# Moving the value transposes to the head of each step's gram chain, into the other PSUM pair, with one merged evacuation

A Trainium2 kernel in raw Bass, reviewed for correctness before it was run.

## The reference

~~~python
import jax, jax.numpy as jnp
from jax import lax
import numpy as np
D_MODEL = 1024
BATCH = 1
SEQ = 2048
DEPTH = 1
CHUNK = 64
CONV_WIDTH = 3
D_CONV = D_MODEL
HEAD_DIM = 64
N_HEADS = D_MODEL // HEAD_DIM
D_RWKV = N_HEADS * HEAD_DIM
DECAY_RANK = 64
AAA_RANK = 64
VMIX_RANK = 32
GATE_RANK = 128
N_EXPERTS = 32
N_GROUPS = 8
EXPERTS_PER_GROUP = N_EXPERTS // N_GROUPS
TOP_K = 2
D_EXPERT = 512
M_BLK = 128
NORM_EPS = 1e-6
LN_X_EPS = 64e-5
N_PLAIN = 3 * D_CONV + 2 * D_MODEL
N_SHIFT = 3 * D_RWKV + DECAY_RANK + AAA_RANK + GATE_RANK
N_IN = N_PLAIN + N_SHIFT
kernel_name = 'hybrid_conv_rwkv7_grouped_moe_trunk'
def rms_norm(x, gain):
    x32 = x.astype(jnp.float32)
    y = x32 * lax.rsqrt(jnp.mean(x32 * x32, axis=-1, keepdims=True) + NORM_EPS)
    return (y * gain.astype(jnp.float32)).astype(x.dtype)
def token_shift(p):
    return jnp.pad(p, ((0, 0), (1, 0), (0, 0)))[:, :-1]
def causal_dwconv(u, w):
    s = u.shape[1]
    up = jnp.pad(u, ((0, 0), (CONV_WIDTH - 1, 0), (0, 0)))
    return sum(up[:, j:j + s] * w[j] for j in range(CONV_WIDTH))
def wkv7(r, decay, k, v, kk, a):
    bn, s = r.shape[0], r.shape[1]
    nc = s // CHUNK
    def to_chunks(t):
        return t.reshape(bn, nc, CHUNK, N_HEADS, HEAD_DIM).transpose(1, 2, 0, 3, 4)
    xs = (to_chunks(r), to_chunks(decay), to_chunks(k), to_chunks(v), to_chunks(kk), to_chunks(a))
    def step(state, inp):
        r_t, w_t, k_t, v_t, kk_t, a_t = inp
        sa = jnp.einsum('bhvk,bhk->bhv', state, kk_t)
        state = (state * w_t[:, :, None, :]
                 - sa[..., None] * (kk_t * a_t)[:, :, None, :]
                 + v_t[..., None] * k_t[:, :, None, :])
        y = jnp.einsum('bhvk,bhk->bhv', state, r_t)
        return state, y
    def chunk_step(state, chunk_inp):
        return lax.scan(step, state, chunk_inp)
    s0 = jnp.zeros((bn, N_HEADS, HEAD_DIM, HEAD_DIM), jnp.float32)
    _, y = lax.scan(chunk_step, s0, xs)
    return y.transpose(2, 0, 1, 3, 4).reshape(bn, s, N_HEADS, HEAD_DIM)
def heads(t):
    return t.reshape(t.shape[0], t.shape[1], N_HEADS, HEAD_DIM)
def token_mixer(h, v_first, w_in, token_mu, conv_w, w0, decay_up, a0, aaa_up, gate_up,
                k_k, k_a, r_k, ln_x_w, ln_x_b, vmix, w_out):
    bn, s, _ = h.shape
    p = h @ w_in
    plain, rw = p[..., :N_PLAIN], p[..., N_PLAIN:]
    rw = rw + (token_shift(rw) - rw) * token_mu
    cb, cc, ch, ga, gb = jnp.split(plain, [D_CONV, 2 * D_CONV, 3 * D_CONV, 3 * D_CONV + D_MODEL], axis=-1)
    y_conv = cb * causal_dwconv(cc * ch, conv_w)
    r, k, v, wd, ad, gd = jnp.split(
        rw, [D_RWKV, 2 * D_RWKV, 3 * D_RWKV, 3 * D_RWKV + DECAY_RANK, 3 * D_RWKV + DECAY_RANK + AAA_RANK], axis=-1)
    w_log = -jax.nn.softplus(-(w0 + jnp.tanh(wd) @ decay_up).astype(jnp.float32)) - 0.5
    decay = jnp.exp(-jnp.exp(w_log))
    a = jax.nn.sigmoid(a0 + ad @ aaa_up)
    g = jax.nn.sigmoid(gd) @ gate_up
    if vmix is None:
        v_first = v
    else:
        vmix_down, vmix_up, v0 = vmix
        v = v + (v_first - v) * jax.nn.sigmoid(v0 + (h @ vmix_down) @ vmix_up)
    kk = heads(k * k_k).astype(jnp.float32)
    kk = kk / jnp.maximum(jnp.sqrt(jnp.sum(kk * kk, axis=-1, keepdims=True)), 1e-12)
    k = k * (1.0 + (a - 1.0) * k_a)
    r_h = heads(r).astype(jnp.float32)
    k_h = heads(k).astype(jnp.float32)
    v_h = heads(v).astype(jnp.float32)
    a_h = heads(a).astype(jnp.float32)
    y = wkv7(r_h, heads(decay), k_h, v_h, kk, a_h)
    mu = jnp.mean(y, axis=-1, keepdims=True)
    var = jnp.mean(jnp.square(y - mu), axis=-1, keepdims=True)
    yn = ((y - mu) * lax.rsqrt(var + LN_X_EPS)).reshape(bn, s, D_RWKV)
    yn = yn * ln_x_w.astype(jnp.float32) + ln_x_b.astype(jnp.float32)
    bonus = jnp.sum(r_h * k_h * r_k.astype(jnp.float32), axis=-1, keepdims=True) * v_h
    y_rwkv = ((yn + bonus.reshape(bn, s, D_RWKV)) * g.astype(jnp.float32)).astype(h.dtype)
    merged = jax.nn.sigmoid(ga) * y_conv + jax.nn.sigmoid(gb) * y_rwkv
    return merged @ w_out, v_first
def moe(h, w_router, router_bias, w_e_in, w_e_out):
    bn, s, d = h.shape
    hf = h.reshape(bn * s, d)
    t = hf.shape[0]
    n_assign = t * TOP_K
    aff = jax.nn.sigmoid((hf @ w_router).astype(jnp.float32))
    sel = (aff + router_bias.astype(jnp.float32)).reshape(t, N_GROUPS, EXPERTS_PER_GROUP)
    gscore = jnp.sum(lax.top_k(sel, TOP_K)[0], axis=-1)
    gsel = jnp.argmax(gscore, axis=-1).astype(jnp.int32)
    cand = jnp.take_along_axis(sel, gsel[:, None, None], axis=1)[:, 0]
    _, local = lax.top_k(cand, TOP_K)
    eidx = gsel[:, None] * EXPERTS_PER_GROUP + local
    wts = jnp.take_along_axis(aff, eidx, axis=-1)
    wts = wts / jnp.sum(wts, axis=-1, keepdims=True)
    flat_e = eidx.reshape(n_assign)
    order = jnp.argsort(flat_e)
    sorted_e = flat_e[order]
    tok = order // TOP_K
    sizes = jnp.bincount(flat_e, length=N_EXPERTS)
    padded = (sizes + M_BLK - 1) // M_BLK * M_BLK
    pad_end = jnp.cumsum(padded)
    pad_start = pad_end - padded
    start = jnp.cumsum(sizes) - sizes
    dest = pad_start[sorted_e] + jnp.arange(n_assign) - start[sorted_e]
    n_rows = n_assign + N_EXPERTS * M_BLK
    n_blocks = n_rows // M_BLK
    buf = jnp.zeros((n_rows, d), h.dtype).at[dest].set(hf[tok])
    blk_e = jnp.minimum(jnp.searchsorted(pad_end, jnp.arange(n_blocks) * M_BLK, side='right'), N_EXPERTS - 1)
    def expert_block(args):
        xb, e = args
        gate, up = jnp.split(xb @ w_e_in[e], 2, axis=-1)
        return (jax.nn.silu(gate) * up) @ w_e_out[e]
    yb = lax.map(expert_block, (buf.reshape(n_blocks, M_BLK, d), blk_e))
    ye = yb.reshape(n_rows, d)[dest] * wts.reshape(n_assign)[order][:, None].astype(h.dtype)
    return jnp.zeros_like(hf).at[tok].add(ye).reshape(bn, s, d)
def setup_inputs(seed: int = 0) -> dict:
    key = jax.random.key(seed)
    ks = jax.random.split(key, 32)
    f32 = jnp.float32
    nrm = lambda k, shape, scale: jax.random.normal(k, shape, f32) * scale
    inv = lambda n: float(n) ** -0.5
    return {
        'x': nrm(ks[0], (BATCH, SEQ, D_MODEL), 1.0),
        'c': nrm(ks[1], (BATCH, D_MODEL), 1.0),
        'w_ada': nrm(ks[2], (DEPTH, D_MODEL, 6 * D_MODEL), 0.5 * inv(D_MODEL)),
        'b_ada': nrm(ks[3], (DEPTH, 6 * D_MODEL), 0.01),
        'norm1_gain': 1.0 + nrm(ks[4], (DEPTH, D_MODEL), 0.05),
        'norm2_gain': 1.0 + nrm(ks[5], (DEPTH, D_MODEL), 0.05),
        'w_in': nrm(ks[6], (DEPTH, D_MODEL, N_IN), inv(D_MODEL)),
        'token_mu': jax.random.uniform(ks[7], (DEPTH, N_SHIFT), f32),
        'conv_w': nrm(ks[8], (DEPTH, CONV_WIDTH, D_CONV), inv(CONV_WIDTH)),
        'w0': jnp.linspace(-6.0, -1.0, D_RWKV, dtype=f32)[None, :] + nrm(ks[9], (DEPTH, D_RWKV), 0.1),
        'decay_up': nrm(ks[10], (DEPTH, DECAY_RANK, D_RWKV), 0.1 * inv(DECAY_RANK)),
        'a0': nrm(ks[11], (DEPTH, D_RWKV), 0.1),
        'aaa_up': nrm(ks[12], (DEPTH, AAA_RANK, D_RWKV), 0.5 * inv(AAA_RANK)),
        'gate_up': nrm(ks[13], (DEPTH, GATE_RANK, D_RWKV), inv(GATE_RANK)),
        'k_k': 0.85 + nrm(ks[14], (DEPTH, D_RWKV), 0.05),
        'k_a': 1.0 + nrm(ks[15], (DEPTH, D_RWKV), 0.05),
        'r_k': nrm(ks[16], (DEPTH, N_HEADS, HEAD_DIM), 0.1),
        'ln_x_w': 1.0 + nrm(ks[17], (DEPTH, D_RWKV), 0.05),
        'ln_x_b': nrm(ks[18], (DEPTH, D_RWKV), 0.01),
        'vmix_down': nrm(ks[19], (DEPTH - 1, D_MODEL, VMIX_RANK), inv(D_MODEL)),
        'vmix_up': nrm(ks[20], (DEPTH - 1, VMIX_RANK, D_RWKV), inv(VMIX_RANK)),
        'v0': nrm(ks[21], (DEPTH - 1, D_RWKV), 0.1),
        'w_out': nrm(ks[22], (DEPTH, D_MODEL, D_MODEL), inv(D_MODEL)),
        'w_router': nrm(ks[23], (D_MODEL, N_EXPERTS), inv(D_MODEL)),
        'router_bias': nrm(ks[24], (N_EXPERTS,), 0.01),
        'w_expert_in': nrm(ks[25], (DEPTH, N_EXPERTS, D_MODEL, 2 * D_EXPERT), inv(D_MODEL)),
        'w_expert_out': nrm(ks[26], (DEPTH, N_EXPERTS, D_EXPERT, D_MODEL), inv(D_EXPERT)),
        'final_gain': 1.0 + nrm(ks[27], (D_MODEL,), 0.05),
    }
def reference(x, c, w_ada, b_ada, norm1_gain, norm2_gain, w_in, token_mu, conv_w, w0,
              decay_up, a0, aaa_up, gate_up, k_k, k_a, r_k, ln_x_w, ln_x_b,
              vmix_down, vmix_up, v0, w_out, w_router, router_bias,
              w_expert_in, w_expert_out, final_gain):
    v_first = None
    cond = jax.nn.silu(c)
    for l in range(DEPTH):
        ada = (cond @ w_ada[l] + b_ada[l])[:, None, :]
        sh1, sc1, g1, sh2, sc2, g2 = jnp.split(ada, 6, axis=-1)
        h = rms_norm(x, norm1_gain[l]) * (1.0 + sc1) + sh1
        vmix = None if l == 0 else (vmix_down[l - 1], vmix_up[l - 1], v0[l - 1])
        mix, v_first = token_mixer(h, v_first, w_in[l], token_mu[l], conv_w[l], w0[l], decay_up[l],
                                   a0[l], aaa_up[l], gate_up[l], k_k[l], k_a[l], r_k[l],
                                   ln_x_w[l], ln_x_b[l], vmix, w_out[l])
        x = x + g1 * mix
        h2 = rms_norm(x, norm2_gain[l]) * (1.0 + sc2) + sh2
        x = x + g2 * moe(h2, w_router, router_bias, w_expert_in[l], w_expert_out[l])
    return rms_norm(x, final_gain)
_drawn_inputs = setup_inputs
def setup_inputs(seed=0):
    import zlib
    import numpy as np
    out = dict(_drawn_inputs(seed))
    spreads = {}
    factors = {'decay_up': 8.0,
     'a0': 4.535,
     'k_k': 4.097,
     'k_a': 3.375,
     'ln_x_w': 3.959,
     'ln_x_b': 34.188}
    for name, (base, spread) in spreads.items():
        noise = np.random.default_rng([zlib.crc32(name.encode()), seed]).standard_normal(out[name].shape)
        drawn = base * np.exp(spread * noise) if base else spread * noise
        out[name] = __import__('jax').numpy.asarray(drawn.astype(out[name].dtype))
    for name, factor in factors.items():
        out[name] = (out[name] * factor).astype(out[name].dtype)
    return out
~~~

## The kernel before

This version passed the check below.

Parts that the change does not touch are left out, as marked.

~~~python
import math
from contextlib import ExitStack
import concourse.bass as bass
from concourse import mybir
F32 = mybir.dt.float32
I32 = mybir.dt.int32
U32 = mybir.dt.uint32
ALU = mybir.AluOpType
ACT = mybir.ActivationFunctionType
AX = mybir.AxisListType
ds = bass.ds
P = 128
D = 1024
KT = D // P
T = 2048
G = 512
NG = T // G
C = 64
NC = G // C
STEPS = KT * NG
NTILE = T // P
HD = 64
NE = 32
NGRP = 8
EPG = NE // NGRP
DE = 512
NS = T * 2 // P
NP = NE // 2
NB = NS + NP
NF = 4
NBLK = NB
RING = 8
EPS = 1e-6
LNX_EPS = 64e-5
DECAY_SCALE = -math.exp(-0.5)
TINY_SHIFT = 2.0 ** 30
N_PLAIN = 5 * D
RANK_COL = N_PLAIN + 3 * D
COLS = [("k", N_PLAIN + D), ("r", N_PLAIN), ("v", N_PLAIN + 2 * D), ("ch", 2 * D), ("cc", D), ("cb", 0),
        ("ga", 3 * D), ("gb", 4 * D)]
(Q_MUR, Q_MUK, Q_MUV, Q_KK, Q_KA, Q_A0, Q_W0, Q_RK, Q_LNW, Q_LNB, Q_CW0, Q_CW1, Q_CW2, Q_N1, Q_OMR, Q_OMK,
 Q_OMV, Q_OKA) = range(18)
NLOAD = 14
NQ = 18
def level(lv, hops):
    return [("Z", lv, (0, 1)), hops[0], ("QT", lv - 1, (0, 1)), hops[1], ("T", lv, (0, 1)), hops[2],
            ("TR", lv, (0, 1)), hops[3]]
def sched_plan():
    n = [(kind, c) for c in range(NC) for kind in ("x", "u", "sy")]
    plan = [("L", 0, (0, 1)), n[0], ("LT", 0, (0,)), n[1], ("LT", 0, (1,)), n[2], ("GK", 0, (0,)), n[3],
            ("GK", 0, (1,)), n[4]]
    plan += [("Z", 1, (0, 1)), n[5], ("TR", 0, (0, 1)), ("T", 1, (0, 1)), n[6], ("TR", 1, (0, 1)), n[7]]
    for lv in range(2, 5):
        plan += level(lv, n[4 * lv:4 * lv + 4])
    plan += [("Z", 5, (0, 1)), n[20], ("QT", 4, (0, 1)), n[21], ("TR", 5, (0, 1)), n[22], ("Q", 5, (0, 1)), n[23]]
    return [("hop" if x[0] in ("x", "u", "sy") else "use",) + x for x in plan if x]
SCHED = sched_plan()
PLAN = [(name, lv, b, 0) for what, name, *more in SCHED if what == "use" and 1 in more[1]
        for lv in more[:1] for b in range(2)]
NUSE = len(PLAN)
assert [x[1:] for x in SCHED if x[0] == "hop"] == [(k, c) for c in range(NC) for k in ("x", "u", "sy")]
def pair_of(u):
    return 1 if u[0] in ("LT", "Z", "T") or u[:2] == ("TR", 5) else 0
def on_act(u):
    return u[0] == "TR" or (u[0] == "QT" and u[2] == 1)
ON_ACT = [u for u in PLAN if on_act(u)]
ON_DVE = [u for u in PLAN if not on_act(u)]
def build(nc, io, out):
    ctx = ExitStack()
    with ctx:
        names = """rows2_in consts_ready c_sig cond_ready par_rows par_T par_ready ada_done ada_row ada_T
        ada_col mod_ready xn_ready rw_in parq_step rank_done rank_carry rank_scaled rank_mixed rank_out
        rank_saved cleared ups_in gate_in wa_in gd_in par_step zdec_done zaaa_done cum_done norm_done
        center_done var_done gup_done bonus_done proj_done sg_ready a_ready carry_saved ksq_ready norm_max
        rk_ready rkbd_ready kk_ready b_ready ch_copied u_carry u_made cb_gated x_done u_done s_done y_done
        x_copied x_begun x_ahead yT_summed Q_near u_copied S_updated S_init yT_copied merged_ready merged_out
        gram_done gram_evac T_seeded Q_half Q_seeded tok_copied wo_in bcast_rows mix_done mixed x1_ready
        xn2_ready logit_done logit_copied aff_ready rank_mm hot_ready idx_mm idx_ready dest_ready blk_ready
        gu_done sig_ready silu_ready act_ready actT_done actT_ready y2_done y_dve y12 x2_ready o_ready
        shift_scaled shifted operands gates branch km_step rn_step P_step hats rs_step yc_step post_step
        conv_step sumsq ln_done rstd tr_done T_act T_dve index_col chain patterns ada_trip pair_go
        first_rows_done""".split()
        S = {n: ctx.enter_context(nc.semaphore(n)) for n in names}
        by_slot = "ada_w x_in mT_in x5_in x1_out xn2_out xg_in y_out".split()
        SL = {n: [ctx.enter_context(nc.semaphore(f"{n}{s}")) for s in range(2)] for n in by_slot}
        for n in "y8_in o_out".split():
            SL[n] = [ctx.enter_context(nc.semaphore(f"{n}{s}")) for s in range(NF)]
        x_rows_in = SL["x_in"] + SL["x5_in"]
        X_USES = NTILE // 2
        w_in_sem = [ctx.enter_context(nc.semaphore(f"w_{n}_in")) for n, _ in COLS]
        ring_sem, RING_BASE = w_in_sem, 16 * KT
        def sb(stack, name, shape, dt=F32):
            return stack.enter_context(nc.sbuf_tensor(name, shape, dt))
        def dram(name, shape, dt=F32):
            return nc.dram_tensor(name, shape, dt, kind="Internal").ap()
        rank_s = dram("rank_s", [2, P, T])
# ... lines 97 to 101 left out
        banks = [ctx.enter_context(nc.psum_tensor(f"bank{i}", [P, 512], F32)) for i in range(4)]
        DUO = [ctx.enter_context(nc.psum_tensor(f"duo{i}", [P, 2, 512], F32)) for i in range(2)]
        PJ = banks[0:2]
        M0, M1 = banks[2], banks[3]
        SA, SB, SC, SD = DUO[0][:, 1, :], DUO[1][:, 0, :], DUO[1][:, 1, :], DUO[0][:, 0, :]
        banks += [SA, SB, SC, SD]
        PAIRS = [(SD, SA), (SB, SC)]
        TB = [PJ[0], PJ[1], SA, SB]
        ident = sb(ctx, "ident", [P, P])
        ones_bd = sb(ctx, "ones_bd", [P, P])
        center = sb(ctx, "center", [P, P])
# ... lines 113 to 118 left out
        PT = sb(ctx, "PT", [P, NQ, KT])
# ... lines 120 to 129 left out
        UP = sb(main, "UP", [P, 3, P])
# ... lines 131 to 167 left out
        AR = [sb(p4, f"AR{x}", [P, NC, 2 * HD]) for x in range(2)]
# ... lines 169 to 174 left out
        Kb = sb(p4, "Kb", [P, NC, HD])
        tok = [sb(p4, f"tok{x}", [P, 3, NC, HD]) for x in range(2)]
        T3 = sb(p4, "T3", [P, 3, G + 1])
        kt = sb(p4, "kt", [P, G])
# ... lines 179 to 182 left out
        sg = sb(p4, "sg", [P, G])
        at = sb(p4, "at", [P, G])
        km = sb(p4, "km", [P, G])
        kk = sb(p4, "kk", [P, G])
# ... lines 187 to 214 left out
        IDX = sb(ctx, "IDX", [P, NB], U32)
        blk = sb(ctx, "blk", [1, NS + 2 * NP], I32)
        pc = ExitStack()
        RW = NTILE * NE
# ... lines 219 to 293 left out
        ADA_OF = [(4, 5), (6, 7), (8, 9), (10, 11)]
        EARLY = NTILE - 4
# ... lines 296 to 326 left out
        X_SLOTS = (0, 1, 4, 5)
# ... lines 328 to 334 left out
        NDV, NTK = len(ON_DVE), len(ON_ACT)
        def wait_gram(eng, i, u):
            eng.wait_ge(S["gram_done"], i * NUSE + use_at[u] + 1)
        def wait_evac(eng, i, u):
            if u in evac_at:
                eng.wait_ge(S["gram_evac"], i * NDV + evac_at[u] + 1)
            else:
                eng.wait_ge(S["tok_copied"], i * NTK + tok_at[u] + 1)
        def bank(u):
            return PAIRS[pair_of(u)][u[2]]
        def Q_of(p, b):
            return Qm[p][:, :, :].rearrange("p (a k) t -> p k a t", a=2)[:, 2 * b:2 * b + 2]
        def turned_in(u):
            return bank(u)[:, 0:2 * P].rearrange("p (k a t) -> p k a t", k=2, a=2)
        def first(i):
            return isinstance(i, int) and i == 0
        HALF = (slice(0, 64), slice(64, 128))
# ... lines 352 to 355 left out
        XB, YB = PJ, (M0, M1)
        X_LAST, Y_LAST = (SD, SA), (SB, SC)
# ... lines 358 to 364 left out
        def _(sp):
# ... lines 366 to 502 left out
            OWNER = {}
# ... lines 504 to 564 left out
        def _(pool):
            nc.gpsimd.memset(ident[:, :], 0.0).then_inc(S["patterns"], 1)
            nc.gpsimd.memset(low[:, :], 1.0).then_inc(S["patterns"], 1)
            nc.gpsimd.memset(upp[:, :], 1.0).then_inc(S["patterns"], 1)
# ... lines 569 to 585 left out
            def seeds(i, p):
                wait_evac(pool, i, ("L", 0, 1, 0))
                nc.gpsimd.tensor_tensor(Tm[:, :, :], Tm[:, :, :], over8(idents[:, :]), ALU.add).then_inc(S["T_seeded"], 1)
                wait_evac(pool, i, ("LT", 0, 0, 0))
                pool.wait_ge(S["T_seeded"], i + 1)
                for a in range(2):
# ... lines 592 to 598 left out
                hat(i, p, Bb, 4)
                wait_gram(pool, i, ("GK", 0, 1, 0))
                hat(i, p, Kb, 5)
            seeds(0, 0)
# ... lines 603 to 661 left out
        def _(pe):
            mm, tr = nc.tensor.matmul, nc.tensor.transpose
            pe.wait_ge(S["patterns"], 6)
            pe.wait_ge(S["rows2_in"], 16 * 4)
            tr(PJ[1][:, 0:66], rows2[:, :], ident[0:66, 0:66]).then_inc(S["par_T"], 1)
            pe.wait_ge(S["par_rows"], 16 * 14)
            tr(PJ[0][:, 0:112], rows1[:, :], ident[0:112, 0:112]).then_inc(S["par_T"], 1)
            pe.wait_ge(S["cond_ready"], 1)
            def ada(n):
# ... lines 671 to 679 left out
            def ada_columns(n):
                pe.wait_ge(S["ada_row"], n + 1)
                tr((SC, SD)[n % 2][:, P:2 * P], adar[:, n % 2, :], ident[:, :]).then_inc(S["ada_T"], 1)
            def transpose_x(g):
                pe.wait_ge(S["xn_ready"], 4 * g + 4)
# ... lines 685 to 717 left out
            pe.wait_ge(S["ada_col"], 12)
            tr(SA[0:48, 0:P], adaT[:, :], ident[:, :]).then_inc(S["ada_T"], 1)
            def tile_no(i):
                return i // NG
            def zdec(i):
                pe.wait_ge(S["wa_in"], i * 16 + 16)
                pe.wait_ge(S["ups_in"], tile_no(i) * 32 + 32)
                if not first(i):
                    pe.wait_ge(S["tok_copied"], i * NTK)
                pe.sem_inc(S["pair_go"])
                mm(SB[:, :], UP[0:64, 0, :], WAc[0:64, :], start=True, stop=True).then_inc(S["zdec_done"], 1)
            def zaaa(i):
                mm(SC[:, :], UP[64:128, 1, :], WAc[64:128, :], start=True, stop=True).then_inc(S["zaaa_done"], 1)
            def norm(i):
                pe.wait_ge(S["ksq_ready"], i + 1)
                pe.wait_ge(S["a_ready"], i + 1)
                if prior2(i) is not None:
                    pe.wait_ge(S["yT_summed"], i - 1)
                if not first(i):
                    pe.wait_ge(S["branch"], i * 3)
                mm(M0[:, :], ones_bd[:, :], sq[:, :], start=True, stop=True).then_inc(S["norm_done"], 1)
            def gup(i):
                pe.wait_ge(S["gd_in"], i * 16 + 16)
                pe.wait_ge(S["gate_in"], tile_no(i) * 16 + 16)
                if prior2(i) is None:
                    pe.wait_ge(S["P_step"], i * 2 + 2)
                else:
                    pe.wait_ge(S["yc_step"], i * 2 - 2)
                mm(M1[:, :], UP[:, 2, :], GDc[:, :], start=True, stop=True).then_inc(S["gup_done"], 1)
            def bonus(i):
                pe.wait_ge(S["rk_ready"], i + 1)
                pe.wait_ge(S["rkbd_ready"], i + 1)
                if prior2(i) is None:
                    pe.wait_ge(S["norm_max"], i + 1)
                else:
                    pe.wait_ge(S["rs_step"], i * 2 - 3)
                mm(M0[:, :], rkbd[:, :], rk[:, :], start=True, stop=True).then_inc(S["bonus_done"], 1)
# ... lines 755 to 765 left out
            def proj(i, j):
                pe.wait_ge(w_in_sem[j], tile_no(i) * 16 + 16)
                if j >= 2:
                    wait_released(j - 2, i)
                elif not first(i):
                    wait_released(j + 6, i - 1)
                    if prior2(i) is not None:
# ... lines 773 to 777 left out
            def seq_ahead(q, c, p, xb=XB):
                if c == 0:
                    if isinstance(q, int) and q == STEPS - 1:
                        pe.wait_ge(S["yT_summed"], q)
                    else:
                        pe.wait_ge(S["gates"], q * 2 + 4)
                    pe.wait_ge(S["gram_evac"], q * NDV + NDV)
                    pe.wait_ge(S["tok_copied"], q * NTK + NTK)
                    pe.wait_ge(S["Q_seeded"], q + 1)
                    pe.sem_inc(S["pair_go"])
                k, a = divmod(c, 2)
                h = 1 - a
                mm(xb[a][HALF[h], 2 * HD:3 * HD], GKb[p][HALF[a], 4 * h + k, HD:2 * HD], tok[p][HALF[a], 0, 2 * k + h, :],
                   start=True, stop=True).then_inc(S["x_begun"], 1)
            def seq_x(q, c, p, xb=XB):
                if c == 0:
                    pe.wait_ge(S["S_init"], q + 1)
                else:
                    pe.wait_ge(S["S_updated"], q * NC + c)
                    pe.wait_ge(S["u_copied"], q * NC + c)
                pe.sem_inc(S["pair_go"])
                k, a = divmod(c, 2)
                bk = xb[1 - a]
                mm(bk[HALF[a], 0:HD], GKb[p][HALF[a], 4 * a + k, HD:2 * HD], tok[p][HALF[a], 0, 2 * k + a, :],
                   start=True, stop=False)
                for h in (1 - a, a):
# ... lines 804 to 815 left out
            def seq_sy(q, c, p, xb=XB, yb=YB):
# ... lines 817 to 822 left out
                k, a = divmod(c, 2)
                ha, cs = HALF[a], slice(c * C, c * C + C)
                for h in range(2):
                    mm(xb[a][HALF[h], HD:2 * HD], tok[p][ha, 2, 2 * k + h, :], tok[p][ha, 0, 2 * k + h, :],
                       start=True, stop=False)
                for h in range(2):
                    ins = mm(xb[a][HALF[h], HD:2 * HD], tok[p][ha, 1, 2 * k + h, :], ut[ha, h, :],
                             start=False, stop=True)
                ins.then_inc(S["s_done"], 1)
                for h in range(2):
                    mm(yb[a][HALF[h], cs], tok[p][ha, 0, 2 * k + h, :], GKb[p][ha, 4 * h + k, 0:HD],
                       start=True, stop=False)
                for h in range(2):
                    mm(yb[a][HALF[h], cs], ut[ha, h, :], LTb[p][ha, 4 * h + k, 0:HD], start=False, stop=h != a)
                for h in range(2):
                    ins = mm(yb[h][HALF[h], cs], St[HALF[h], c % 2, :], AR[p][HALF[h], c, 0:HD],
                             start=h != a, stop=True)
                ins.then_inc(S["y_done"], 1)
                if c + 1 < NC:
                    seq_ahead(q, c + 1, p, xb)
            def operands_of(kind, lv, b):
                if kind == "Z":
                    return [("LT", 0, b, 0)] if lv == 1 else [("T", lv - 1, b, 0)]
                if kind in ("T", "Q"):
                    return [("Z", lv, b, 0)] + ([("QT", lv - 1, b, 0)] if lv > 1 else [])
                if kind == "QT":
                    return [("T", lv, b, 0)]
                return []
            TILES = ((0, 0), (1, 1), (0, 1), (1, 0))
            def turned(kind, lv, p):
                k = lv % 2 * 2
                for b in range(2):
                    cs = slice(2 * (k + b), 2 * (k + b) + 2)
                    rows = (vt[:, P * (k + b):P * (k + b) + P], Bb[:, cs, :].rearrange("p c t -> p (c t)"),
                            Kb[:, cs, :].rearrange("p c t -> p (c t)"))[lv // 2]
                    tr(bank((kind, lv, b, 0))[:, 0:P], rows, ident[:, :]).then_inc(S["gram_done"], 1)
            def turned_T(lv):
                for k in range(4):
                    bk = bank(("QT", lv, k // 2, 0))
                    ins = tr(bk[:, k % 2 * P:k % 2 * P + P], Tm[:, 2 * k:2 * k + 2, :].rearrange("p h t -> p (h t)"),
                             ident[:, :])
                    if k % 2:
                        ins.then_inc(S["gram_done"], 1)
            def four_tiles(kind, lv, turns, p):
                bks = [bank((kind, lv, b, 0)) for b in range(2)]
                for k in range(2 * turns[0], 2 * turns[-1] + 2):
                    for n, (r, o) in enumerate(TILES):
                        rows, half = HALF[r], HALF[o]
                        a, h = (r, o) if kind == "Z" else (o, r)
                        c, e = 2 * k + a, 4 * h + k
                        one, two = bks[r][half, k * HD:k * HD + HD], bks[r][half, k * P:k * P + P]
                        if kind == "L":
                            ins = mm(one, AR[p][rows, c, HD:2 * HD], Bb[rows, c, :], start=True, stop=True)
                        elif kind == "LT":
                            ins = mm(two, Bb[rows, c, :], AR[p][rows, c, :], start=True, stop=True)
                        elif kind == "GK":
                            ins = mm(two, Kb[rows, c, :], AR[p][rows, c, :], start=True, stop=True)
                        elif kind == "Z":
                            ins = mm(one, LTb[p][rows, e, HD:2 * HD], Tm[rows, 2 * k + h, :], start=True, stop=True)
                        else:
                            ins = mm(one, Qm[p][rows, slot_of(c), :], Zm[rows, slot_of(c), :], start=True, stop=True)
                        if k == 3 and n >= 2:
                            ins.then_inc(S["gram_done"], 1)
            def two_tiles(lv, p):
                bks = [bank(("Q", lv, b, 0)) for b in range(2)]
                for turn in range(2):
                    for k in range(4):
                        for b in range(2):
                            c, hp = 4 * b + k, HALF[(turn + b) % 2]
                            ins = mm(bks[b][hp, k * HD:k * HD + HD], Zm[hp, c, :], Qm[p][hp, c, :],
                                     start=True, stop=True)
                            if turn and k == 3:
                                ins.then_inc(S["gram_done"], 1)
            def product(i, p, kind, lv, turns):
                if 0 in turns:
                    reads = [r for b in range(2) for r in operands_of(kind, lv, b)]
                    held = [u for u in PLAN[:use_at[kind, lv, 0, 0]] if pair_of(u) == pair_of((kind, lv))]
                    reads += held[-2:]
                    if kind == "L" and not first(i):
                        pe.wait_ge(S["gram_evac"], i * NDV)
                    for engines in (evac_at, tok_at):
                        mine = [r for r in reads if r in engines]
                        if mine:
                            wait_evac(pe, i, max(mine, key=lambda r: use_at[r]))
                    if (kind, lv) == ("Z", 1):
                        pe.wait_ge(S["T_seeded"], i + 1)
                    if (kind, lv) == ("T", 1):
                        pe.wait_ge(S["Q_seeded"], i + 1)
                    if kind == "GK":
                        pe.wait_ge(S["operands"], i * 5 + 5)
                    if kind == "TR":
                        pe.wait_ge((S["shifted"], S["hats"], S["hats"])[lv // 2],
                                   (i * 3 + 3, i * 2 + 1, i * 2 + 2)[lv // 2])
                    pe.sem_inc(S["pair_go"])
                if kind == "TR":
                    turned(kind, lv, p)
                elif kind == "QT":
                    turned_T(lv)
                elif kind == "Q":
                    two_tiles(lv, p)
                else:
                    four_tiles(kind, lv, turns, p)
            def inverse_and_recurrence(i, p):
                q = prior(i)
                if q is not None:
                    seq_ahead(q, 0, 1 - p)
                pe.wait_ge(S["operands"], i * 5 + 4)
                for what, name, *more in SCHED:
                    if what == "use":
                        product(i, p, name, *more)
                    elif q is not None:
                        {"x": seq_x, "u": seq_u, "sy": seq_sy}[name](q, more[0], 1 - p)
            def head(i):
                zdec(i)
                zaaa(i)
                proj(i, 0)
                proj(i, 1)
                proj(i, 2)
                norm(i)
                proj(i, 3)
                proj(i, 4)
            def tail(i, p):
                q = prior2(i)
                if q is not None:
                    pe.wait_ge(S["P_step"], i * 2 + 2)
                    centred(q)
                proj(i, 5)
                if q is not None:
                    variance(q)
                proj(i, 6)
                gup(i)
                proj(i, 7)
                bonus(i)
                inverse_and_recurrence(i, p)
            pe.wait_ge(S["cleared"], 5)
            head(0)
            tail(0, 0)
            head(1)
            tail(1, 1)
            head(2)
            with pe.Fori(1, STEPS // 2 - 1) as h:
# ... lines 964 to 1008 left out
            def xn_T(n, s):
                pe.wait_ge(S["xn2_ready"], n + 1)
                for half in range(2):
                    if not first(n):
                        pe.wait_ge((S["T_act"], S["T_dve"])[half], NTILE + n)
                    for k in range(4):
                        kk_ = 4 * half + k
                        ins = tr((SA, SB)[half][:, k * P:k * P + P], xn2[:, s, kk_ * P:kk_ * P + P], ident[:, :])
                    ins.then_inc(S["tr_done"], 1)
            def logits(n, s):
                pe.wait_ge(S["T_act"], NTILE + n + 1)
                pe.wait_ge(S["T_dve"], NTILE + n + 1)
                if not first(n):
                    pe.wait_ge(S["logit_copied"], n)
                for k in range(KT):
# ... lines 1024 to 1054 left out
            pe.wait_ge(S["rank_mm"], 5)
            mm(M0[0:1, 0:NB], bcol[:, 0:1], ident[:, 0:NB], start=True, stop=True)
            mm(M1[0:1, 0:2 * NP], bcol[:, 1:2], pcol[:, :], start=True, stop=True).then_inc(S["rank_mm"], 1)
            for j in range(2):
# ... lines 1059 to 1065 left out
            LANE = (slice(0, 64), slice(64, 128))
            def rows_T(h, s):
                n, slot = h * 6 + s, s % 2
                pe.wait_ge(SL["xg_in"][slot], (h * 3 + s // 2 + 1) * 16)
                for half in range(2):
                    if not first(n):
                        pe.wait_ge((S["T_act"], S["T_dve"])[half], 2 * NTILE + n)
                    for k in range(4):
# ... lines 1074 to 1076 left out
            def gate_up(h, s):
# ... lines 1078 to 1082 left out
                for part in range(2):
# ... lines 1084 to 1087 left out
                    for half in range(2):
                        cols = slice(half * DE, half * DE + DE)
                        for k in range(KT // 2):
# ... lines 1091 to 1094 left out
                            else:
                                for lane, r in zip(LANE, parts):
                                    ins = mm(GU[half][lane, :], xT[:, slot, kk_, lane], ring_rows(r)[:, k, cols],
                                             start=kk_ == 0, stop=kk_ == KT - 1)
                    ins.then_inc(S["gu_done"] if part else S["first_rows_done"], 1)
            def act_T(h, s):
                n, slot = h * 6 + s, s % 2
# ... lines 1102 to 1141 left out
            LAST_H = NB // 6 - 1
# ... lines 1143 to 1150 left out
        def _(act):
# ... lines 1152 to 1158 left out
            plain += [rows_of(io["norm1_gain"])]
            for q, rows in enumerate(plain):
                act.dma_start(rows1[8 * q:8 * q + 8, :], rows).then_inc(S["par_rows"], 16)
            act.wait_ge(S["par_ready"], 1)
            fn(csig[:, :], PT2[:, 10:18], ACT.Sigmoid).then_inc(S["c_sig"], 1)
            def norm_x(g):
# ... lines 1165 to 1170 left out
                act.wait_ge(S["sumsq"], 4 * g + 4)
                cols = slice(4 * g, 4 * g + 4)
                fn(xst[:, 1, cols], xst[:, 0, cols], ACT.Ln, scale=1.0 / D, bias=epsc[:, 0:1]).then_inc(S["ln_done"], 4)
                act.wait_ge(S["ln_done"], 4 * g + 4)
# ... lines 1175 to 1180 left out
            def rank_scale(g, m):
                n = 2 * g + m
                if g:
                    act.wait_ge(S["rank_mixed"], n - 1)
                    fn(rsc[:, m, 0:1], rsc[:, m, G:G + 1], ACT.Copy).then_inc(S["rank_carry"], 1)
                    act.wait_ge(S["rank_carry"], n - 1)
                else:
                    act.wait_ge(S["cleared"], 2)
                act.wait_ge(S["rank_done"], n + 1)
                fn(rsc[:, m, 1:G + 1], (M0, M1)[m][:, :], ACT.Copy, scale=PT2[:, 8 + m:9 + m])\
                    .then_inc(S["rank_scaled"], 1)
            def rank_out(g, m):
# ... lines 1193 to 1195 left out
                if m == 0:
                    fn(rout[0:64, 0, :], rmx[0:64, 0, :], ACT.Tanh)
                    fn(rout[64:128, 0, :], rmx[64:128, 0, :], ACT.Copy).then_inc(S["rank_out"], 1)
                else:
                    fn(rout[:, 1, :], rmx[:, 1, :], ACT.Sigmoid).then_inc(S["rank_out"], 1)
            norm_x(0)
# ... lines 1202 to 1213 left out
            def copy_begun(q, c, xb=XB):
                act.wait_ge(S["x_begun"], q * NC + c + 1)
                hp = HALF[1 - c % 2]
                fn(xsb[hp, :], xb[c % 2][hp, 2 * HD:3 * HD], ACT.Copy, scale=-1.0).then_inc(S["x_ahead"], 1)
            def copy_x(q, c, xb=XB):
                act.wait_ge(S["x_done"], q * NC + c + 1)
                fn(xs[:, :], xb[1 - c % 2][:, 0:HD], ACT.Copy, scale=-1.0).then_inc(S["x_copied"], 1)
            def copy_u(q, c, xb=XB):
                act.wait_ge(S["u_done"], q * NC + c + 1)
                ha = HALF[c % 2]
                for h in range(2):
                    ins = fn(ut[ha, h, :], xb[h][ha, 0:HD], ACT.Copy)
                ins.then_inc(S["u_copied"], 1)
            def copy_y(q, yb=YB):
                act.wait_ge(S["y_done"], q * NC + NC)
                if not first(q):
                    act.wait_ge(S["merged_ready"], q)
                for hp, bk in zip(HALF, yb):
                    ins = fn(yT[hp, :], bk[hp, :], ACT.Copy)
                ins.then_inc(S["yT_copied"], 1)
            def centre(q, bk=M1):
                act.wait_ge(S["center_done"], q + 1)
                fn(yc[:, :], bk[:, :], ACT.Copy).then_inc(S["yc_step"], 1)
                fn(sq[:, :], bk[:, :], ACT.Square).then_inc(S["yc_step"], 1)
            def rstd(q, bk=M0):
# ... lines 1239 to 1242 left out
            def step(i, p):
                q, q2 = prior(i), prior2(i)
                act.wait_ge(S["par_step"], i + 1)
                if not first(i):
                    act.wait_ge(S["shifted"], i * 3)
                fn(T3[:, :, 0:1], T3[:, :, G:G + 1], ACT.Copy, scale=nz[:, ds(group(i), 1)]).then_inc(S["carry_saved"], 1)
                act.wait_ge(S["carry_saved"], i + 1)
                def scaled(m, q_mu):
                    act.wait_ge(S["proj_done"], i * 8 + m + 1)
                    fn(T3[:, m, 1:G + 1], PJ[m % 2][:, :], ACT.Copy, scale=par[:, q_mu:q_mu + 1])\
                        .then_inc(S["shift_scaled"], 1)
                act.wait_ge(S["zdec_done"], i + 1)
                fn(sg[:, :], SB[:, :], ACT.Sigmoid, bias=par[:, Q_W0:Q_W0 + 1]).then_inc(S["sg_ready"], 1)
                act.wait_ge(S["zaaa_done"], i + 1)
                if not first(i):
                    act.wait_ge(S["b_ready"], i)
                fn(at[:, :], SC[:, :], ACT.Sigmoid, bias=par[:, Q_A0:Q_A0 + 1]).then_inc(S["a_ready"], 1)
                scaled(0, Q_MUK)
                act.wait_ge(S["shifted"], i * 3 + 1)
                if not first(i):
                    act.wait_ge(S["branch"], i * 3 - 2)
                fn(sq[:, :], kt[:, :], ACT.Square, scale=par[:, Q_KK:Q_KK + 1]).then_inc(S["ksq_ready"], 1)
                scaled(1, Q_MUR)
                scaled(2, Q_MUV)
                act.wait_ge(S["cum_done"], i + 1)
                if not first(i):
                    act.wait_ge(S["operands"], i * 5 - 2)
                    act.wait_ge(S["operands"], i * 5 - 3)
                fn(Pb[:, :, 1:C + 1], Pinv[:, :].rearrange("p (c t) -> p c t", t=C), ACT.Exp, scale=DECAY_SCALE)\
                    .then_inc(S["P_step"], 1)
                act.wait_ge(S["P_step"], i * 2 + 1)
                fn(Pinv[:, :], Pinv[:, :], ACT.Exp, scale=-DECAY_SCALE).then_inc(S["P_step"], 1)
                act.wait_ge(S["norm_max"], i + 1)
                fn(rn[:, :], rn[:, :], ACT.Ln, scale=TINY_SHIFT).then_inc(S["rn_step"], 1)
                act.wait_ge(S["rn_step"], i * 2 + 1)
                fn(rn[:, :], rn[:, :], ACT.Exp, scale=-0.5, bias=epsc[:, 2:3]).then_inc(S["rn_step"], 1)
                act.wait_ge(S["proj_done"], i * 8 + 4)
                fn(chs[:, :], PJ[1][:, :], ACT.Copy).then_inc(S["ch_copied"], 1)
                if q2 is not None:
                    centre(q2)
                    rstd(q2)
                act.wait_ge(S["proj_done"], i * 8 + 7)
                act.wait_ge(S["u_made"], i + 1)
                fn(chs[:, :], PJ[0][:, :], ACT.Sigmoid).then_inc(S["gates"], 1)
                act.wait_ge(S["proj_done"], i * 8 + 8)
                if q2 is not None:
                    act.wait_ge(S["post_step"], q2 * 4 + 4)
                fn(gg[p][:, :], PJ[1][:, :], ACT.Sigmoid).then_inc(S["gates"], 1)
                def copy_tok(m):
                    u = ("TR", m, 1, 0)
                    k = m % 2 * 2
                    wait_gram(act, i, u)
                    fn(tok[p][:, m // 2, 2 * k:2 * k + 4, :].rearrange("p (b h) t -> p b (h t)", b=2),
                       DUO[pair_of(u)][:, :, 0:P], ACT.Copy).then_inc(S["tok_copied"], 2)
                turned = None
                if q is not None:
                    copy_begun(q, 0)
                for what, name, *more in SCHED:
                    if what == "hop" and q is not None:
                        if name == "sy" and more[0] + 1 < NC:
                            copy_begun(q, more[0] + 1)
                        if name == "x":
                            copy_x(q, more[0])
                        if name == "u":
                            copy_u(q, more[0])
                    if turned is not None:
                        copy_tok(turned)
                        turned = None
                    if what == "use" and name == "TR":
                        turned = more[0]
                    if what == "use" and name == "QT":
                        u = ("QT", more[0], 1, 0)
                        wait_gram(act, i, u)
                        fn(Q_of(p, 1), turned_in(u), ACT.Copy).then_inc(S["tok_copied"], 1)
                if q is not None:
                    copy_y(q)
            act.wait_ge(S["cleared"], 5)
            step(0, 0)
            step(1, 1)
            with act.Fori(1, STEPS // 2) as h:
                step(h * 2, 0)
                step(h * 2 + 1, 1)
            for c in range(NC):
                copy_begun(STEPS - 1, c, X_LAST)
                copy_x(STEPS - 1, c, X_LAST)
                copy_u(STEPS - 1, c, X_LAST)
                if c == 0:
                    centre(STEPS - 2, M1)
                if c == 1:
                    rstd(STEPS - 2, M1)
            copy_y(STEPS - 1, Y_LAST)
# ... lines 1334 to 1336 left out
            def norm2(n, s):
                act.wait_ge(S["x1_ready"], n + 1)
                if not first(n):
                    act.wait_ge(S["sumsq"], NTILE + n)
                fn(sq5[:, :], x1t[:, s], ACT.Square, accum_out=st5[:, s, 0:1]).then_inc(S["sumsq"], 1)
# ... lines 1342 to 1351 left out
            def copy_logits(n):
                act.wait_ge(S["logit_done"], n + 1)
                fn(aff[:, ds(n * NE, NE)], SC[:, 0:NE], ACT.Copy).then_inc(S["logit_copied"], 1)
            def affinity(part):
                act.wait_ge(S["logit_copied"], (EARLY, NTILE)[part])
# ... lines 1357 to 1386 left out
            def actT(n, s):
                act.wait_ge(S["actT_done"], n + 1)
                if not (isinstance(n, int) and n < 2):
                    act.wait_ge(S["y2_done"], n - 1)
                fn(aT[:, s], banks[6][:, :], ACT.Copy).then_inc(S["actT_ready"], 1)
            act.wait_ge(S["idx_ready"], 1)
            def store_y(h, s):
# ... lines 1394 to 1410 left out
            LAST_H = NB // 6 - 1
# ... lines 1412 to 1423 left out
            def rstd8(n, s):
                pair = slice(s, s + 2)
                act.wait_ge(S["sumsq"], 2 * NTILE + n + 2)
                fn(st8[:, pair, 1], st8[:, pair, 0], ACT.Ln, scale=1.0 / D, bias=epsc[:, 0:1]).then_inc(S["ln_done"], 1)
# ... lines 1428 to 1438 left out
        def _(dve):
            V = nc.vector
# ... lines 1441 to 1591 left out
            def mixed(i, m, t, q_om):
                dve.wait_ge(S["shift_scaled"], i * 3 + m + 1)
                if m == 2 and not first(i):
                    wait_gram(dve, i - 1, ("TR", 1, 1, 0))
                V.scalar_tensor_tensor(out=t[:, :], in0=PJ[m % 2][:, :], scalar=par[:, q_om:q_om + 1],
                                       in1=T3[:, m, 0:G], op0=ALU.mult, op1=ALU.add).then_inc(S["shifted"], 1)
# ... lines 1598 to 1603 left out
            def step(i, p):
# ... lines 1605 to 1654 left out
                dve.wait_ge(S["operands"], i * 5 + 3)
                V.tensor_tensor(kk[:, :], kk[:, :], at[:, :], ALU.mult).then_inc(S["b_ready"], 1)
                dve.wait_ge(S["P_step"], i * 2 + 2)
                dve.wait_ge(S["b_ready"], i + 1)
# ... lines 1659 to 1719 left out
                def half_seeds():
                    dve.wait_ge(S["gram_evac"], i * NDV + evac_at["LT", 0, 1, 0] + 1)
                    for a in range(2):
                        ins = V.tensor_tensor(Qm[p][HALF[1], 4 * a:4 * a + 4, :], LTb[p][HALF[a], 4:8, HD:2 * HD],
# ... lines 1724 to 1785 left out
            TT, TS, RED = V.tensor_tensor, V.tensor_scalar, V.tensor_reduce
# ... lines 1787 to 1791 left out
            PART = [(0, EARLY), (EARLY, NTILE)]
# ... lines 1793 to 2005 left out
_INS = ['x', 'c', 'w_ada', 'b_ada', 'norm1_gain', 'norm2_gain', 'w_in', 'token_mu', 'conv_w', 'w0', 'decay_up', 'a0',
        'aaa_up', 'gate_up', 'k_k', 'k_a', 'r_k', 'ln_x_w', 'ln_x_b', 'w_out', 'w_router', 'router_bias',
        'w_expert_in', 'w_expert_out', 'final_gain']
def kernel(**inputs):
# ... lines 2010 to 2015 left out
    for name in _INS:
        a = _np.ascontiguousarray(inputs[name])
        arrays[f"in_{name}_dram"] = a
        io[name] = nc.dram_tensor(f"in_{name}_dram", a.shape, _mybir.dt.from_np(a.dtype), kind="ExternalInput").ap()
    out = nc.dram_tensor("out_0_dram", (1, T, D), F32, kind="ExternalOutput").ap()
# ... lines 2021 to 2024 left out
~~~

## The change

The two transposes that turn the mixed values `vt` into token-major `tok[p][:, 0]` depend only on `shifted`, so they are taken out of the middle of the inverse chain and issued first, before `seq_ahead` and before the wait on `operands`. They move to the PSUM pair `(SB, SC)`, side by side in columns 0:128 and 128:256. ScalarE then drains both with a single activation over `DUO[1]` instead of two, adding 4 to `tok_copied` at once. The schedule that follows loses two uses, which shortens the chain between `Z 1` and level 2.

~~~diff
--- before.py
+++ after.py
@@ -46,11 +46,11 @@
     return [("Z", lv, (0, 1)), hops[0], ("QT", lv - 1, (0, 1)), hops[1], ("T", lv, (0, 1)), hops[2],
             ("TR", lv, (0, 1)), hops[3]]
 def sched_plan():
     n = [(kind, c) for c in range(NC) for kind in ("x", "u", "sy")]
-    plan = [("L", 0, (0, 1)), n[0], ("LT", 0, (0,)), n[1], ("LT", 0, (1,)), n[2], ("GK", 0, (0,)), n[3],
+    plan = [("TR", 0, (0, 1)), ("TR", 1, (0, 1)), ("L", 0, (0, 1)), n[0], ("LT", 0, (0,)), n[1], ("LT", 0, (1,)), n[2], ("GK", 0, (0,)), n[3],
             ("GK", 0, (1,)), n[4]]
-    plan += [("Z", 1, (0, 1)), n[5], ("TR", 0, (0, 1)), ("T", 1, (0, 1)), n[6], ("TR", 1, (0, 1)), n[7]]
+    plan += [("Z", 1, (0, 1)), n[5], ("T", 1, (0, 1)), n[6], n[7]]
     for lv in range(2, 5):
         plan += level(lv, n[4 * lv:4 * lv + 4])
     plan += [("Z", 5, (0, 1)), n[20], ("QT", 4, (0, 1)), n[21], ("TR", 5, (0, 1)), n[22], ("Q", 5, (0, 1)), n[23]]
     return [("hop" if x[0] in ("x", "u", "sy") else "use",) + x for x in plan if x]
@@ -59,9 +59,9 @@
         for lv in more[:1] for b in range(2)]
 NUSE = len(PLAN)
 assert [x[1:] for x in SCHED if x[0] == "hop"] == [(k, c) for c in range(NC) for k in ("x", "u", "sy")]
 def pair_of(u):
-    return 1 if u[0] in ("LT", "Z", "T") or u[:2] == ("TR", 5) else 0
+    return 1 if u[0] in ("LT", "Z", "T") or u[0] == "TR" and u[1] in (0, 1, 5) else 0
 def on_act(u):
     return u[0] == "TR" or (u[0] == "QT" and u[2] == 1)
 ON_ACT = [u for u in PLAN if on_act(u)]
 ON_DVE = [u for u in PLAN if not on_act(u)]
@@ -854,9 +854,10 @@
                 for b in range(2):
                     cs = slice(2 * (k + b), 2 * (k + b) + 2)
                     rows = (vt[:, P * (k + b):P * (k + b) + P], Bb[:, cs, :].rearrange("p c t -> p (c t)"),
                             Kb[:, cs, :].rearrange("p c t -> p (c t)"))[lv // 2]
-                    tr(bank((kind, lv, b, 0))[:, 0:P], rows, ident[:, :]).then_inc(S["gram_done"], 1)
+                    at = slice(P, 2 * P) if lv == 1 else slice(0, P)
+                    tr(bank((kind, lv, b, 0))[:, at], rows, ident[:, :]).then_inc(S["gram_done"], 1)
             def turned_T(lv):
                 for k in range(4):
                     bk = bank(("QT", lv, k // 2, 0))
                     ins = tr(bk[:, k % 2 * P:k % 2 * P + P], Tm[:, 2 * k:2 * k + 2, :].rearrange("p h t -> p (h t)"),
@@ -897,9 +898,11 @@
                 if 0 in turns:
                     reads = [r for b in range(2) for r in operands_of(kind, lv, b)]
                     held = [u for u in PLAN[:use_at[kind, lv, 0, 0]] if pair_of(u) == pair_of((kind, lv))]
                     reads += held[-2:]
-                    if kind == "L" and not first(i):
+                    if (kind, lv) == ("TR", 0) and not first(i):
+                        pe.wait_ge(S["tok_copied"], i * NTK)
+                    if (kind, lv) in (("TR", 0), ("L", 0)) and not first(i):
                         pe.wait_ge(S["gram_evac"], i * NDV)
                     for engines in (evac_at, tok_at):
                         mine = [r for r in reads if r in engines]
                         if mine:
@@ -923,12 +926,14 @@
                 else:
                     four_tiles(kind, lv, turns, p)
             def inverse_and_recurrence(i, p):
                 q = prior(i)
+                for what, name, *more in SCHED[0:2]:
+                    product(i, p, name, *more)
                 if q is not None:
                     seq_ahead(q, 0, 1 - p)
                 pe.wait_ge(S["operands"], i * 5 + 4)
-                for what, name, *more in SCHED:
+                for what, name, *more in SCHED[2:]:
                     if what == "use":
                         product(i, p, name, *more)
                     elif q is not None:
                         {"x": seq_x, "u": seq_u, "sy": seq_sy}[name](q, more[0], 1 - p)
@@ -1294,11 +1299,14 @@
                     wait_gram(act, i, u)
                     fn(tok[p][:, m // 2, 2 * k:2 * k + 4, :].rearrange("p (b h) t -> p b (h t)", b=2),
                        DUO[pair_of(u)][:, :, 0:P], ACT.Copy).then_inc(S["tok_copied"], 2)
                 turned = None
+                wait_gram(act, i, ("TR", 1, 1, 0))
+                fn(tok[p][:, 0, :, :].rearrange("p (m b h) t -> p b m (h t)", m=2, b=2),
+                   DUO[1][:, :, 0:2 * P].rearrange("p b (m x) -> p b m x", m=2), ACT.Copy).then_inc(S["tok_copied"], 4)
                 if q is not None:
                     copy_begun(q, 0)
-                for what, name, *more in SCHED:
+                for what, name, *more in SCHED[2:]:
                     if what == "hop" and q is not None:
                         if name == "sy" and more[0] + 1 < NC:
                             copy_begun(q, more[0] + 1)
                         if name == "x":
~~~

## The check

The check is the build for the chip, then a run in the instruction-level simulator with its race detector on. The run must end, and the outputs must be finite and agree with the reference within bounds. The ways it can end:

A. it passes
B. a data race: two accesses to the same memory (SBUF, PSUM or DRAM) that nothing orders, a PSUM bank conflict among them
C. a semaphore race: a wait that different increments can meet, or an increment or clear that is not ordered with a wait and can change what the wait sees
D. deadlock or hang: instructions wait on each other for ever, whether the build finds the cycle, the simulator stops, or the run times out
E. NaN or inf turns up in an output or on the way
F. wrong values: finite, but they differ from the reference by more than the check allows
G. a read of memory that was never written or still holds another tile's data, or an access out of bounds
H. the build refuses the kernel: no space, an operand or instruction that the hardware rules do not allow, or a check of the builder such as low-precision accumulation
I. the chip stops the program with an error

## The review, before the run

**Plan and counts.** `PLAN` now begins TR0b0, TR0b1, TR1b0, TR1b1, L, LT, GK, Z1, T1. It has 23 uses of two banks, so `NUSE` is 46. `ON_ACT` holds 12 TR and 4 QT entries, so `NTK` is 16, and `NDV` is 30. ScalarE adds 4 + 4×1 + 4×2 = 16 to `tok_copied` per step, which matches. The hop order is unchanged, so the assert on `SCHED` holds.

**PE against ScalarE at the new head (least trust).** PE calls `product` for TR 0 and then for TR 1.
- For TR 0, `held` is built from `PLAN[:0]` and is empty. PE waits for `shifted >= 3i+3` and issues two transposes, which bring `gram_done` to 46i+2.
- For TR 1, `use_at` is 2, so `held` scans `PLAN[:2]`. The new `pair_of` returns 1 for both TR 0 and TR 1, so `reads += held[-2:]` adds both TR 0 entries.
- They are in `tok_at`, so `wait_evac(pe, i, ("TR", 0, 1, 0))` becomes `tok_copied >= 16i + 2`. PE must pass this before it issues any TR 1 transpose.
- ScalarE's only increment that can meet this is the merged copy. In front of that copy stands `wait_gram(act, i, ("TR", 1, 1, 0))`, which is `gram_done >= 46i + 4`.

At i = 0, PE needs `tok_copied >= 2` while it is 0, and ScalarE needs `gram_done >= 4` while it is 2. Only the missing TR 1 transposes can add the other two. The two engines therefore wait on each other.

Possible ways out are closed.
- The `if 0 in turns` branch is taken, because turns is `(0, 1)`.
- The diff adds special cases only for `("TR", 0)` and `("L", 0)`; nothing exempts TR 1 from the `held` rule.
- The old order worked because `copy_tok(0)` waited only on TR 0 and ran before TR 1.
- `tok_copied` starts step i at exactly 16i, since ScalarE adds exactly 16 per step and `zdec` already waits for `i * NTK`. No surplus is left over.
- No shown code on another engine increments `tok_copied`. The omitted index tables would need to be something other than positions in `PLAN` and `ON_ACT` to change this.

The `held` rule guards a PSUM pair against being rewritten before it is drained. With disjoint columns and one later copy, TR 1 does not need that guard.

**Bank reuse at the head.** `SB` and `SC` carry `zdec` and `zaaa` earlier in the step. `norm` waits on `a_ready`, and `gup` or `tail` waits on `P_step`, which follows ScalarE's reads. The prior step's uses are covered by `tok_copied >= 16i` and `gram_evac >= 30i`. LT's `held` is now TR 1, so PE would wait for 16i+4 before overwriting the pair. Safe.

**`vt` and `tok[p]`.** `mixed` with m = 2 still waits for TR 1 of step i−1 before it rewrites `vt`. `tok[p]` was last read by the recurrence of step i−2, which PE issues during step i−1, ahead of these transposes. Safe.

**Layout of the merged copy.** The output view `(m b h) t` puts chunk-head index 4m+2b+h at the same place as the old `2*k:2*k+4` with k = 2m. The input takes bank b and columns 128m to 128m+127, matching `at` in `turned`. `DUO[1]` is `(SB, SC)`, the new pair. The shapes are [128, 2, 2, 128] on both sides. Safe.

**Other waits.** L has no pair-0 predecessor in its step and takes `gram_evac >= 30i`. T1 follows Z1 on pair 1, and TR 2 follows QT 1 on pair 0. Both sides iterate `SCHED[2:]` consistently. The local name `at` in `turned` shadows nothing that function uses.

**Numerics.** Values and dtypes are unchanged.

Chances: A 3%, B 2%, C 1%, D 91%, E 0.5%, F 1%, G 0.5%, H 1%, I 0%.

Forecast: D

## The result

The version deadlocked.

~~~text
DeadlockException: Deadlock detected!
simulate(): machine quiescent with 14 timeline(s) still parked — deadlock:
  core 0 I-1318: parked on SemWait { wait: SyncWait { sync_type: semaphore, id: 165, ant_name: Some("gram_evac"), wait_mode: sem_ge_imm, wait_value: Some(2), wait_reg: None }, receive_overhead_ns: 35 }
  core 0 I-1320: parked on DeviceAcquire { device: Engine { engine: Pool, component: WAIT_STAGE }, role: OTHER, parts: DeviceParts { mask: 65535, mode: 0 } }
  core 0 I-132: parked on SemWait { wait: SyncWait { sync_type: semaphore, id: 128, ant_name: Some("zaaa_done"), wait_mode: sem_ge_imm, wait_value: Some(2), wait_reg: None }, receive_overhead_ns: 0 }
  core 0 I-2544: parked on SemWait { wait: SyncWait { sync_type: semaphore, id: 169, ant_name: Some("tok_copied"), wait_mode: sem_ge_imm, wait_value: Some(2), wait_reg: None }, receive_overhead_ns: 12 }
  core 0 I-8254: parked on SemWait { wait: SyncWait { sync_type: semaphore, id: 164, ant_name: Some("gram_done"), wait_mode: sem_ge_imm, wait_value: Some(4), wait_reg: None }, receive_overhead_ns: 4 }
  core 0 I-9740: parked on SemWait { wait: SyncWait { sync_type: semaphore, id: 164, ant_name: Some("gram_done"), wait_mode: sem_ge_imm, wait_value: Some(5), wait_reg: None }, receive_overhead_ns: 7 }
  core 0 I-9742: parked on DeviceAcquire { device: Engine { engine: DVE, component: WAIT_STAGE }, role: OTHER, parts: DeviceParts { mask: 65535, mode: 0 } }
  core 0 I-9744: parked on DeviceAcquire { device: Engine { engine: DVE, component: WAIT_STAGE }, role: OTHER, parts: DeviceParts { mask: 65535, mode: 0 } }
  core 0 I-9746: parked on DeviceAcquire { device: Engine { engine: DVE, component: WAIT_STAGE }, role: OTHER, parts: DeviceParts { mask: 65535, mode: 0 } }
  core 0 I-9748: parked on DeviceAcquire { device: Engine { engine: DVE, component: WAIT_STAGE }, role: OTHER, parts: DeviceParts { mask: 65535, mode: 0 } }
  core 0 I-9749: parked on DeviceAcquire { device: Engine { engine: DVE, component: WAIT_STAGE }, role: OTHER, parts: DeviceParts { mask: 65535, mode: 0 } }
  core 0 I-9751: parked on DeviceAcquire { device: Engine { engine: DVE, component: WAIT_STAGE }, role: OTHER, parts: DeviceParts { mask: 65535, mode: 0 } }
  core 0 I-9753: parked on DeviceAcquire { device: Engine { engine: DVE, component: WAIT_STAGE }, role: OTHER, parts: DeviceParts { mask: 65535, mode: 0 } }
  core 0 I-9754: parked on DeviceAcquire { device: Engine { engine: DVE, component: WAIT_STAGE }, role: OTHER, parts: DeviceParts { mask: 65535, mode: 0 } }
  Core 0: PE waits for ACT, ACT waits for PE.
[cut]
~~~

## The repair

A later version passed the same check. Against the failing version:

~~~diff
--- before.py
+++ after.py
@@ -892,19 +892,19 @@
                             c, hp = 4 * b + k, HALF[(turn + b) % 2]
                             ins = mm(bks[b][hp, k * HD:k * HD + HD], Zm[hp, c, :], Qm[p][hp, c, :],
                                      start=True, stop=True)
                             if turn and k == 3:
                                 ins.then_inc(S["gram_done"], 1)
             def product(i, p, kind, lv, turns):
                 if 0 in turns:
                     reads = [r for b in range(2) for r in operands_of(kind, lv, b)]
                     held = [u for u in PLAN[:use_at[kind, lv, 0, 0]] if pair_of(u) == pair_of((kind, lv))]
-                    reads += held[-2:]
+                    reads += [] if (kind, lv) == ("TR", 1) else held[-2:]
                     if (kind, lv) == ("TR", 0) and not first(i):
                         pe.wait_ge(S["tok_copied"], i * NTK)
                     if (kind, lv) in (("TR", 0), ("L", 0)) and not first(i):
                         pe.wait_ge(S["gram_evac"], i * NDV)
                     for engines in (evac_at, tok_at):
                         mine = [r for r in reads if r in engines]
                         if mine:
                             wait_evac(pe, i, max(mine, key=lambda r: use_at[r]))
                     if (kind, lv) == ("Z", 1):
~~~

## Why

**The lines.** An unchanged wait in `product` meets a merged copy. The new plan starts `("TR", 0, (0, 1)), ("TR", 1, (0, 1))`. The new `pair_of` sends both to pair 1 through `u[0] == "TR" and u[1] in (0, 1, 5)`. The unchanged rule `reads += held[-2:]` makes a product that has turn 0 wait for evacuation of the last two earlier uses of its pair. TR 1 had this same wait before the change, when both products shared pair 0; the separate `copy_tok(0)` met it.

On ScalarE, one copy now serves both products. It stands behind `wait_gram(act, i, ("TR", 1, 1, 0))` and ends with `.then_inc(S["tok_copied"], 4)`.

**Code order on PE, step 0.** `inverse_and_recurrence` first runs `product` for TR 0. `held` is empty, and `turned` issues two transposes, each adding 1 to `gram_done`, which reaches 2.

Next comes `product` for TR 1. `held` is taken from `PLAN[:2]`, which is the two TR 0 entries, so `wait_evac` asks for `tok_copied >= 0 * 16 + 1 + 1 = 2`. The TR 1 transposes, which would add 2 more to `gram_done`, stand after that wait.

**Code order on ScalarE, step 0.** The first wait of the transposing part is `gram_done >= 0 * 46 + 3 + 1 = 4`. The copy that raises `tok_copied` from 0 to 4 stands after it.

So the PE waits for a copy, and that copy waits for transposes which stand behind the PE's own wait. In the code shown, every other increment of these two semaphores stands later in the same two instruction streams.

**The message.** It lists `tok_copied` with `Some(2)` and `gram_done` with `Some(4)`, and the printed part ends with `PE waits for ACT, ACT waits for PE.` The values place the stop in step 0; in step 1 they would be 18 and 50.

Other parked waits follow from it. `gram_done` at 5 is the first bank of L, at position 4 in `PLAN`. `gram_evac` at 2 is what `wait_evac(pool, i, ("L", 0, 1, 0))` asks for in `seeds(0, 0)`. L is never reached.

**The repair.** One line changes: `reads += [] if (kind, lv) == ("TR", 1) else held[-2:]`. The PE then issues all four transposes in a row, `gram_done` reaches 4, and the copy runs.

This is a cure. The dropped wait protected nothing that needed protecting:
- TR 1 writes columns 128 to 255 and TR 0 columns 0 to 127 of the same banks.
- ScalarE reads neither until both are done.
- The Trainium skill's "PSUM — Partial Sum Buffer" allows several transposes packed in one bank, since nothing accumulates.

The pair stays guarded on both sides. Before TR 0, in every step but the first, PE waits for `i * NTK` and `i * NDV`. After TR 1, LT's `held` is the TR 1 entries, so it waits for `tok_copied >= 16i + 4`, which the merged copy supplies exactly.

The move of TR 0 and TR 1 to the head, the column slice `at`, the layout of the merged copy and the `SCHED[2:]` loops are untouched by the repair, and the repaired version passed with them.

**Not settled.** The definitions of `use_at`, `tok_at` and `evac_at` are left out. Reading them as positions in `PLAN`, `ON_ACT` and `ON_DVE` reproduces the values traced above. The code behind the parked wait on `zaaa_done` at 2 is left out too, and the tool output is cut.

## On a chip

A chip would hang as well, because two in-order instruction streams each stand at a semaphore wait that only the other's later instruction can meet. The Trainium skill's "Debugging Trainium Hangs" names unsatisfiable semaphore waits as a cause of kernel hangs; the failing version was not run on a chip.

## The review in hindsight

The review was right in both letter and cause. The step that decided it was running the generic `held` rule on the new plan instead of reading only the edited lines: "`held` scans `PLAN[:2]`. The new `pair_of` returns 1 for both TR 0 and TR 1". That showed that the unchanged line still makes the wait `tok_copied >= 16i + 2`.

It then set beside this the one increment that could meet the wait and the `gram_done >= 46i + 4` in front of it. The tool printed the same numbers for i = 0, namely 2 and 4. It also checked for a surplus in `tok_copied` and for an exemption of TR 1 in the diff, and found neither.

Its remark that "TR 1 does not need that guard" is what the repair implements. The layout, the counts and the bank reuse that it marked safe agree with the repaired version, which kept those lines and passed. No real flaw stands out.

## What to carry to other kernels

When two drains are merged into one, list every wait that an earlier drain used to meet. A producer that waits between its two parts for the first part's drain can never pass once that drain waits for the second part.

When a schedule is reordered or a use changes its bank, evaluate the generated waits again for the new order, including those made by unchanged lines. Write the first trip's wait values for both engines side by side with the increments that stand before each wait.
